# A change to a kernel

A Trainium2 kernel in Tile for eight cores. Each change is traced through the code before it is run; then its result is given, and at the end why.

## The inputs

From the reference program:

~~~python
D_MODEL = 1024
BATCH = 1
SEQ = 1024
DEPTH = 1
CHUNK = 64
HEAD_DIM = 64
RWKV_WIDTH = D_MODEL // 2
ATT_WIDTH = D_MODEL - RWKV_WIDTH
MIX_WIDTH = RWKV_WIDTH + ATT_WIDTH
RWKV_HEADS = RWKV_WIDTH // HEAD_DIM
ATT_HEADS = ATT_WIDTH // HEAD_DIM
KV_HEADS = 2
GROUP = ATT_HEADS // KV_HEADS
KV_WIDTH = KV_HEADS * HEAD_DIM
WINDOW = 128
WINDOW_CHUNKS = WINDOW // CHUNK
DECAY_LORA = 32
ICLR_LORA = 32
VALUE_LORA = 32
GATE_LORA = 96
D_FF = 2816
CONV_WIDTH = 3
N_ATT_COLS = ATT_WIDTH + 2 * KV_WIDTH
N_RWKV_COLS0 = 3 * RWKV_WIDTH + DECAY_LORA + ICLR_LORA + GATE_LORA
N_RWKV_COLS = N_RWKV_COLS0 + VALUE_LORA
N_IN0 = N_ATT_COLS + N_RWKV_COLS0
N_IN = N_ATT_COLS + N_RWKV_COLS
RMS_EPS = 1e-6
LNX_EPS = 64e-5
NEG_INF = -1e30
kernel_name = "hybrid_rwkv7_swa_sink_convffn_adaln"
~~~

The reference program's inputs, by name, type and shape, before any split over the cores:

~~~text
x: bfloat16 [1, 1024, 1024]
c: bfloat16 [1, 1024]
ada_w: bfloat16 [1, 1024, 6144]
ada_b: bfloat16 [1, 6144]
norm_mix_g: bfloat16 [1, 1024]
norm_ffn_g: bfloat16 [1, 1024]
w_in0: bfloat16 [1024, 2464]
w_in: bfloat16 [0, 1024, 2496]
shift_mu0: bfloat16 [1696]
shift_mu: bfloat16 [0, 1728]
rwkv_w0: bfloat16 [1, 512]
rwkv_w_up: bfloat16 [1, 32, 512]
rwkv_a0: bfloat16 [1, 512]
rwkv_a_up: bfloat16 [1, 32, 512]
rwkv_v0: bfloat16 [0, 512]
rwkv_v_up: bfloat16 [0, 32, 512]
rwkv_g_up: bfloat16 [1, 96, 512]
rwkv_k_k: bfloat16 [1, 512]
rwkv_k_a: bfloat16 [1, 512]
rwkv_r_k: bfloat16 [1, 8, 64]
rwkv_lnx_g: bfloat16 [1, 512]
rwkv_lnx_b: bfloat16 [1, 512]
attn_q_gain: bfloat16 [1, 64]
attn_k_gain: bfloat16 [1, 64]
attn_sinks: bfloat16 [1, 8]
w_out: bfloat16 [1, 1024, 1024]
ffn_w_up: bfloat16 [1, 1024, 5632]
ffn_conv_w: bfloat16 [1, 3, 5632]
ffn_conv_b: bfloat16 [1, 5632]
ffn_w_down: bfloat16 [1, 2816, 1024]
~~~

## The kernel

This version passes the check below. Parts that the changes do not touch are left out, as marked.

~~~python
import math
import ml_dtypes
import numpy as np
import concourse.bass as bass
import concourse.tile as tile
from concourse import mybir
from concourse.libnrt import logical_to_physical_core_id
from concourse.replica_groups import PhysicalAddress, get_dma_mask_from_physical
BF = mybir.dt.bfloat16
F32 = mybir.dt.float32
U8 = mybir.dt.uint8
ACT = mybir.ActivationFunctionType
OP = mybir.AluOpType
GROUPS = [list(range(8))]
E05 = math.exp(-0.5)
REF = 32.0 * E05
NEG = -1e30
def input_shard_spec():
    s = ("core_a", "core_b", "hbm")
    return {
        "x": (None, s, None),
        "ada_w": (None, None, s),
# ... lines 23 to 33 left out
    }
def _consts():
    eye = np.eye(128, dtype=np.float32)
    blk = np.kron(np.eye(2, dtype=np.float32), np.ones((64, 64), np.float32))
# ... lines 38 to 54 left out
def kernel(tc, ins, outs):
    nc = tc.nc
    V, A, G, T, SP = nc.vector, nc.scalar, nc.gpsimd, nc.tensor, nc.sync
# ... lines 58 to 66 left out
    with es:
# ... lines 68 to 70 left out
        def after(a, b, kind=mybir.DependencyClass.Sync):
            tc.add_manual_dep(a.ins, b.ins.name, mybir.DependencyInfo(kind, mybir.DependencyReason.DATA), reason="order")
        NOSYNC = mybir.DependencyClass.NoSync
        def bank(dt=F32):
            return ps.tile([128, 512 if dt == F32 else 1024], dt, name="b", tag="b")
        def abank(dt=F32):
            return ps.tile([128, 512 if dt == F32 else 1024], dt, name="a", tag="a", bufs=2)
        def cbank(dt=F32):
            return ps.tile([128, 512 if dt == F32 else 1024], dt, name="c", tag="c", bufs=1)
        def gbank(dt=F32):
            return ps.tile([128, 512 if dt == F32 else 1024], dt, name="g", tag="g", bufs=1)
# ... lines 82 to 85 left out
        adaw = pep.tile([128, 8, 768], BF, name="adaw")
        wr = pep.tile([128, 8, 3, 64], BF, name="wr")
        xall = pep.tile([128, 4, 8, 256], BF, name="xall")
        xs = pep.tile([128, 1024], BF, name="xs")
        xsT = pep.tile([128, 8, 128], BF, name="xsT")
        junk = pep.tile([128, 1024], BF, name="junk")
        wl = pep.tile([128, 8, 160], BF, name="wl")
        hown = pep.tile([128, 8, 192], BF, name="hown")
        wa = pep.tile([128, 8, 768], BF, name="wa")
        hT = pep.tile([128, 8, 1088], BF, name="hT")
        xo = p1p.tile([128, 1024], BF, name="xo")
        SP.dma_start(out=xo[:], in_=x[0])
        crow = p1p.tile([16, 128], BF, name="crow")
        A.dma_start(out=crow[0:8, :], in_=ins["c"][0, :].rearrange("(k p) -> k p", p=128))
        A.dma_start(out=crow[8:16, :], in_=ins["norm_mix_g"][0, :].rearrange("(k p) -> k p", p=128))
        adav = ins["ada_w"][0].rearrange("(k p) n -> p k n", p=128)
        cons = keep.tile([128, 576], BF, name="cons")
        A.dma_start(out=cons[:], in_=cst_d[:])
        adab = p1p.tile([6, 128], BF, name="adab")
        A.dma_start(out=adab[:], in_=ins["ada_b"][0, :].rearrange("(j p) -> j p", p=128))
# ... lines 106 to 108 left out
        SP.dma_start(out=wl[:, :, 0:64], in_=wv[:, :, 2304:2368])
        for m in (1, 0, 2):
            SP.dma_start(out=wr[:, :, m, :], in_=wv[:, :, bass.ds(pid * 64 + (768 + 512 * m), 64)])
        NR = 8
        prow = p1p.tile([NR, 128], BF, name="prow")
        V.memset(prow[:], 0.0)
        def dup(eng, row, ap, prow=prow):
            return eng.dma_start(out=prow[row:row + 1, :].rearrange("o (t c) -> o t c", t=2),
                          in_=ap.unsqueeze(0).unsqueeze(0).to_broadcast([1, 2, 64]))
        mu = ins["shift_mu0"]
        R_W0, R_A0, R_KK, R_MR, R_MK, R_MV, R_ML, R_MG = range(8)
        R_KA, R_RK, R_LG, R_LB, R_QG, R_KG = range(6)
        prow2 = p1p.tile([6, 128], BF, name="prow2")
        G.dma_start(out=prow[R_MR:R_MR + 3, :].rearrange("m (t c) -> m t c", t=2),
                    in_=mu[0:1536].rearrange("(m c) -> m c", m=3)[:, bass.ds(pid * 64, 64)].unsqueeze(1).to_broadcast([3, 2, 64]))
        dup(G, R_ML, mu[1536:1600])
        G.dma_start(out=prow[R_MG:R_MG + 1, 0:96], in_=mu[1600:1696].unsqueeze(0))
# ... lines 126 to 128 left out
        lup = p1p.tile([128, 2, 64], BF, name="lup")
        V.memset(lup[0:64], 0.0)
        G.dma_start(out=lup[0:32, 0, :], in_=ins["rwkv_w_up"][0])
        G.dma_start(out=lup[32:64, 1, :], in_=ins["rwkv_a_up"][0])
# ... lines 133 to 135 left out
        ident = cons[:, 0:128]
        oblk = cons[:, 128:256]
# ... lines 138 to 140 left out
        ident32 = keep.tile([128, 128], F32, name="ident32")
        V.tensor_copy(out=ident32[:], in_=ident)
        refp = keep.tile([128, 5], F32, name="refp")
# ... lines 144 to 146 left out
        wb = cbank()
        def warm(n, behind=None):
            for i in range(n):
                t = T.matmul(wb[:], ident, cons[:, 0:512], start=True, stop=True)
                if behind is not None and i == 0:
                    after(t, behind, NOSYNC)
            return t
        pb = abank(BF)
        T.transpose(pb[:, 0:16], crow[:], ident[0:16, 0:16])
        cT = keep.tile([128, 16], F32, name="cT")
        V.tensor_copy(out=cT[:], in_=pb[:, 0:16])
        cth = p1p.tile([128, 8], F32, name="cth")
        A.activation(out=cth[:], in_=cT[:, 0:8], func=ACT.Exp, scale=-1.0)
        V.tensor_scalar(out=cth[:], in0=cth[:], scalar1=1.0, scalar2=None, op0=OP.add)
        V.reciprocal(out=cth[:], in_=cth[:])
        csil = p1p.tile([128, 8], BF, name="csil")
        V.tensor_tensor(out=csil[:], in0=cth[:], in1=cT[:, 0:8], op=OP.mult)
        ss = p1p.tile([128, 1], F32, name="ss")
        A.activation(out=junk[:], in_=xo[:], func=ACT.Square, accum_out=ss[:])
        A.activation(out=ss[:], in_=ss[:], func=ACT.Ln, scale=1.0 / 1024, bias=refp[:, 3:4])
        rst_i = A.activation(out=ss[:], in_=ss[:], func=ACT.Exp, scale=-0.5)
        V.tensor_scalar(out=xs[:], in0=xo[:], scalar1=ss[:, 0:1], scalar2=None, op0=OP.mult)
        pt = bank(BF)
        for k in range(8):
            T.transpose(pt[:, 128 * k:128 * k + 128], xs[:, 128 * k:128 * k + 128], ident)
        V.tensor_copy(out=xsT[:], in_=pt[:].rearrange("p (k t) -> p k t", k=8))
        xoT = keep.tile([128, 8, 130], F32, name="xoT")
        pt = bank(BF)
        for k in range(8):
            T.transpose(pt[:, 128 * k:128 * k + 128], xo[:, 128 * k:128 * k + 128], ident)
        A.copy(out=xoT[:, :, 2:130], in_=pt[:].rearrange("p (k t) -> p k t", k=8))
# ... lines 178 to 182 left out
        m6 = p1p.tile([128, 6], F32, name="m6")
        V.tensor_copy(out=m6[:], in_=pa[:, 0:6])
        pa2 = abank()
        w1_ = warm(2, T.transpose(pa2[0:6, 0:128], m6[:], ident32[:]))
        m6r = keep.tile([6, 128], F32, name="m6r")
# ... lines 188 to 190 left out
        prm = keep.tile([128, 32], F32, name="prm")
        V.tensor_copy(out=prm[:, 0:NR], in_=pp[:, 0:NR])
        def P(i):
            return prm[:, i:i + 1]
        V.tensor_scalar(out=prm[:, 16:21], in0=prm[:, R_MR:R_MG + 1], scalar1=-1.0, scalar2=1.0, op0=OP.mult, op1=OP.add)
        M1 = {R_MR: 16, R_MK: 17, R_MV: 18, R_ML: 19, R_MG: 20}
        V.tensor_scalar(out=prm[:, 21:23], in0=prm[:, R_W0:R_A0 + 1], scalar1=0.5, scalar2=None, op0=OP.mult)
        HW0, HA0 = P(21), P(22)
        mall = keep.tile([48, 128], F32, name="mall")
        with tc.collective(replica_groups=GROUPS, shared_outs=[mall[:], xall[:]], sems=5) as cc:
            def gather(q):
                return cc.remote_dma_broadcast_einops(xall[:, q], xsT[:, 2 * q:2 * q + 2, :].rearrange("p k t -> p (k t)"),
                                                      remote_sem=cc.sems[q], repeat="R p f -> S p R f")
# ... lines 204 to 207 left out
            gather(3)
            cc.wait_inc(cc.sems[4], n, acquire=[mall[:]])
            for q in range(4):
                cc.wait_inc(cc.sems[q], n, acquire=[xall[:, q]])
        warm(9, w1_)
        pm = abank()
        warm(5, T.transpose(pm[:, 0:48], mall[:], ident32[0:48, 0:48]))
        mod = keep.tile([128, 48], F32, name="mod")
        modi = V.tensor_copy(out=mod[:], in_=pm[:, 0:48])
        SH1, SC1, G1, SH2, SC2, G2 = [mod[:, 8 * s:8 * s + 8] for s in range(6)]
        gs1 = keep.tile([128, 8], F32, name="gs1")
        V.scalar_tensor_tensor(out=gs1[:], in0=SC1, scalar=1.0, in1=cT[:, 8:16], op0=OP.add, op1=OP.mult)
# ... lines 220 to 230 left out
        msk = p1p.tile([128, 1024], U8, name="msk")
        late.append(SP.dma_start(out=msk[:], in_=msk_d[:]))
        late.append(SP.dma_start(out=wa[:], in_=wv[:, :, 0:768]))
        late.append(SP.dma_start(out=wl[:, :, 64:160], in_=wv[:, :, 2368:2464]))
        gup = p1p.tile([96, 64], BF, name="gup")
        late.append(SP.dma_start(out=gup[:], in_=ins["rwkv_g_up"][0]))
        amk = p1p.tile([128, 192], BF, name="amk")
        late.append(SP.dma_start(out=amk[:], in_=am_d[bass.ds(pid, 1), :, :].rearrange("o p c -> p (o c)")))
        snk = p1p.tile([128, 8], BF, name="snk")
        late.append(SP.dma_start(out=snk[:], in_=ins["attn_sinks"][0, :].partition_broadcast(128)))
        wout = wp.tile([128, 8, 1024], BF, name="wout")
        late.append(SP.dma_start(out=wout[:], in_=ins["w_out"][0].rearrange("(k p) n -> p k n", p=128)))
        flg = keep.tile([128, 1], F32, name="flg")
        late.append(SP.dma_start(out=flg[:], in_=fl_d[bass.ds(pid, 1), :, :].rearrange("o p c -> p (o c)")))
        cw = ins["ffn_conv_w"]
        frow = keep.tile([128, 2, 128], BF, name="frow")
        V.memset(frow[:], 0.0)
        late.append(SP.dma_start(out=frow[0:44, 0, :], in_=ins["ffn_conv_b"][0, :].rearrange("(f p) -> f p", p=128)))
        late.append(SP.dma_start(out=frow[64:108, 0, :], in_=cw[0, 0, :].rearrange("(f p) -> f p", p=128)))
        late.append(SP.dma_start(out=frow[0:44, 1, :], in_=cw[0, 1, :].rearrange("(f p) -> f p", p=128)))
        late.append(SP.dma_start(out=frow[64:108, 1, :], in_=cw[0, 2, :].rearrange("(f p) -> f p", p=128)))
        g2row = keep.tile([8, 128], BF, name="g2row")
        late.append(SP.dma_start(out=g2row[:], in_=ins["norm_ffn_g"][0, :].rearrange("(k p) -> k p", p=128)))
# ... lines 254 to 257 left out
        after(V.tensor_copy(out=lup[64:128], in_=lup[0:64]), htm[0], NOSYNC)
        def proj(w_of_k, b, ks):
            for k in ks:
                for h in range(2):
                    pl_ = T.matmul(b[64 * h:64 * h + 64, :], w_of_k(k), hT[:, k, 64 + 512 * h:576 + 512 * h],
                                   start=(k == 0), stop=(k == 7))
            return pl_
# ... lines 265 to 269 left out
        last = [None]
        def shift(b, mi, dt=BF):
            st = p1p.tile([128, 514], BF, name=f"st{mi}", tag="st", bufs=2)
            sti = A.activation(out=st[:, 1:513], in_=b[:], func=ACT.Copy, scale=P(mi))
            if mi == R_MV:
                after(sti, pti, NOSYNC)
            V.memset(st[0:64, 0:1], 0.0)
            V.tensor_copy(out=st[64:128, 0:1], in_=st[0:64, 512:513])
            p = p1p.tile([128, 512], dt, name=f"p{mi}")
            if mi == R_MV:
                return b, st, p
            last[0] = V.scalar_tensor_tensor(out=p[:], in0=b[:], scalar=P(M1[mi]), in1=st[:, 0:512], op0=OP.mult, op1=OP.add)
            return p
        pl = shift(blkr[0], R_ML)
        th = p1p.tile([128, 512], BF, name="th")
        thi = A.activation(out=th[:], in_=pl[:], func=ACT.Tanh)
        pk = shift(blkr[1], R_MK)
        pki = last[0]
        def lora(wi, src):
            b = abank()
            for h in (0, 64):
                T.matmul(b[h:h + 64, :], lup[h:h + 64, wi, :], src[h:h + 64, :], start=True, stop=True)
            return b
# ... lines 293 to 295 left out
        prm2 = keep.tile([128, 16], F32, name="prm2")
        after(V.tensor_copy(out=prm2[:, 0:6], in_=pp2[:, 0:6]), pki, NOSYNC)
        def P2(i):
            return prm2[:, i:i + 1]
        V.tensor_scalar(out=prm2[:, 8:9], in0=P2(R_KA), scalar1=0.5, scalar2=None, op0=OP.mult)
        V.tensor_scalar(out=prm2[:, 9:10], in0=P2(R_KA), scalar1=-0.5, scalar2=1.0, op0=OP.mult, op1=OP.add)
        V.scalar_tensor_tensor(out=prm2[:, 10:11], in0=P2(R_QG), scalar=0.125, in1=P2(R_KG), op0=OP.mult, op1=OP.mult)
        HKA, FKA = P2(8), P2(9)
# ... lines 304 to 306 left out
        tw = p1p.tile([128, 512], F32, name="tw", tag="f0", bufs=1)
        twi = A.activation(out=tw[:], in_=pw[:], func=ACT.Tanh, scale=0.5, bias=HW0)
        V.tensor_scalar(out=tw[:], in0=tw[:], scalar1=-0.5 * E05, scalar2=-0.5 * E05, op0=OP.mult, op1=OP.add)
        ta = p1p.tile([128, 512], BF, name="ta")
        tai = A.activation(out=ta[:], in_=pal[:], func=ACT.Tanh, scale=0.5, bias=HA0)
        rset = p1p.tile([128, 512], BF, name="rset")
        V.memset(rset[:], 1.0)
        V.memset(rset[:].rearrange("p (c t) -> p c t", c=8)[:, :, 0:1], 0.0)
        cum = p1p.tile([128, 512], F32, name="cum", tag="f1", bufs=1)
        V.tensor_tensor_scan(out=cum[:], data0=rset[:], data1=tw[:], initial=0.0, op0=OP.mult, op1=OP.add)
        kkr = p1p.tile([128, 512], BF, name="kkr")
        V.tensor_scalar(out=kkr[:], in0=pk[:], scalar1=P(R_KK), scalar2=None, op0=OP.mult)
        ksq = p1p.tile([128, 512], BF, name="ksq")
        G.tensor_tensor(out=ksq[:], in0=kkr[:], in1=kkr[:], op=OP.mult)
        pn = bank()
        T.matmul(pn[:], oblk, ksq[:], start=True, stop=True)
        Pt = p1p.tile([128, 8, 68], BF, name="Pt")
        G.memset(Pt[:, :, 3:4], math.exp(REF))
        cum8 = cum[:].rearrange("p (c t) -> p c t", c=8)
        Pc = p1p.tile([128, 8], F32, name="Pc")
        iP = p1p.tile([128, 512], BF, name="iP")
        log_set = A.preload_act_table_set("natural_log_exp_and_others")
        rn = p1p.tile([128, 512], F32, name="rn", tag="f2", bufs=1)
        lni = A.activation(out=rn[:], in_=pn[:], func=ACT.Ln)
        A.activation(out=iP[:], in_=cum[:], func=ACT.Exp, scale=-1.0, bias=refp[:, 1:2])
        A.activation(out=rn[:], in_=rn[:], func=ACT.Exp, scale=-1.0)
        A.activation(out=Pt[:, :, 4:68], in_=cum8, func=ACT.Exp, bias=refp[:, 0:1])
# ... lines 334 to 338 left out
        AR = p1p.tile([128, 2, 512], BF, name="AR")
        s8 = lambda t: t[:].rearrange("p (c t) -> p c t", c=8)
        nega = p1p.tile([128, 512], BF, name="nega")
        V.tensor_scalar(out=nega[:], in0=ta[:], scalar1=-0.5, scalar2=-0.5, op0=OP.mult, op1=OP.add)
        bt = p1p.tile([128, 512], BF, name="bt")
        V.tensor_tensor(out=nega[:], in0=nega[:], in1=kkr[:], op=OP.mult)
        V.tensor_tensor(out=nega[:], in0=nega[:], in1=iP[:], op=OP.mult)
        V.tensor_tensor(out=AR[:, 0, :].rearrange("p (c t) -> p c t", c=8), in0=s8(kkr), in1=Pt[:, :, 3:67], op=OP.mult)
        V.scalar_tensor_tensor(out=bt[:], in0=rn[:], scalar=1e24, in1=nega[:], op0=OP.min, op1=OP.mult)
        V.tensor_tensor(out=AR[:, 1, :].rearrange("p (c t) -> p c t", c=8), in0=s8(pr), in1=Pt[:, :, 4:68], op=OP.mult)
        k2 = p1p.tile([128, 512], BF, name="k2")
        ta2 = p1p.tile([128, 512], BF, name="ta2")
        G.tensor_scalar(out=ta2[:], in0=ta[:], scalar1=HKA, scalar2=FKA, op0=OP.mult, op1=OP.add)
        G.tensor_tensor(out=k2[:], in0=pk[:], in1=ta2[:], op=OP.mult)
        kt = p1p.tile([128, 512], BF, name="kt")
        kti = G.tensor_tensor(out=kt[:], in0=k2[:], in1=iP[:], op=OP.mult)
        rk = p1p.tile([128, 512], BF, name="rk")
        after(G.tensor_tensor(out=rk[:], in0=pr[:], in1=k2[:], op=OP.mult), kti, NOSYNC)
# ... lines 357 to 370 left out
        Q = [slice(0, 64), slice(64, 128)]
        GB = p1p.tile([128, 8, 2, 64], BF, name="GB")
        GK = p1p.tile([128, 8, 2, 64], BF, name="GK")
        M0 = p1p.tile([128, 8, 64], BF, name="M0")
# ... lines 375 to 395 left out
        V.scalar_tensor_tensor(out=pv[:], in0=pvb[:], scalar=P(M1[R_MV]), in1=pvs[:, 0:512], op0=OP.mult, op1=OP.add)
        def incl():
            for h in range(2):
                V.copy_predicated(out=GB[:, 4 * h:4 * h + 4, 1, :], mask=mk14[:, :, 1, :],
                                  data=bs[h][:].rearrange("p (c a t) -> p c a t", c=4, a=2)[:, :, 1, :])
        TM = p1p.tile([128, 8, 3, 64], BF, name="TM")
        X = p1p.tile([128, 8, 128], BF, name="X")
        def time_major(h):
            b = cbank(BF)
            for cl in range(4):
                t1 = slice(128 * cl, 128 * cl + 128)
                for n, src in enumerate((AR[Q[h], 0, t1], bt[Q[h], t1], kt[Q[h], t1], pv[Q[h], t1])):
                    o = 256 * cl + 64 * n
                    T.transpose(b[:, o:o + 64], src, ident[Q[h], Q[h]])
            src = b[:].rearrange("p (c n t) -> p c n t", c=4, n=4)
            A.copy(out=X[:, 4 * h:4 * h + 4, 0:64], in_=src[:, :, 0, :])
            A.copy(out=TM[:, 4 * h:4 * h + 4, :, :], in_=src[:, :, 1:4, :])
        qT = p1p.tile([128, 4, 128], BF, name="qT")
        A.copy(out=qT[:], in_=bq[:].rearrange("p (a t) -> p a t", a=4))
        asq = p1p.tile([128, 704], BF, name="asq")
        A.activation(out=asq[:, 0:512], in_=bq[:], func=ACT.Square)
        A.activation(out=asq[:, 512:704], in_=bkv[:, 0:192], func=ACT.Square)
        va = p1p.tile([96, 128], BF, name="va")
        vb = p1p.tile([96, 128], BF, name="vb")
# ... lines 420 to 424 left out
        gst = p1p.tile([96, 128], BF, name="gst")
        A.activation(out=gst[:], in_=bgo[0:96, 0:128], func=ACT.Copy, scale=prm[0:96, R_MG:R_MG + 1])
        gl = p1p.tile([96, 128], F32, name="gl")
# ... lines 428 to 430 left out
        gso = p1p.tile([96, 128], BF, name="gso")
        A.activation(out=gso[:], in_=gl[:], func=ACT.Exp, scale=-1.0)
        gall = p1p.tile([96, 8, 128], BF, name="gall")
        with tc.collective(replica_groups=GROUPS, shared_outs=[gall[:]], sems=1) as cc:
            n_ = cc.remote_dma_broadcast_einops(gall[:], gso[:], remote_sem=cc.sems[0], repeat="R p f -> S p R f")
            cc.wait_inc(cc.sems[0], n_, acquire=[gall[:]])
        ban = abank()
        for a in range(4):
            T.matmul(ban[:, 2 * a:2 * a + 2], asq[:, 128 * a:128 * a + 128], oblk[:, ::64], start=True, stop=True)
        T.matmul(ban[:, 8:200], oblk, asq[:, 512:704], start=True, stop=True)
        an = p1p.tile([128, 200], F32, name="an")
        A.activation(out=an[:], in_=ban[:, 0:200], func=ACT.Ln, scale=1.0 / 64, bias=refp[:, 3:4])
        A.activation(out=an[:], in_=an[:], func=ACT.Exp, scale=-0.5)
        MR = p1p.tile([128, 8, 3, 64], BF, name="MR", tag="MR", bufs=2)
        inv0 = V.tensor_tensor(out=MR[:, :, 2, :], in0=GB[:, :, 0, :], in1=i64.unsqueeze(1).to_broadcast([128, 8, 64]), op=OP.add)
        def square(h, m, mt, dst, both=True):
            b = bank()
            for _, cl, e in hsubs(h):
                c = 4 * h + cl
                T.matmul(b[Q[e], 128 * cl:128 * cl + 64], mt(Q[e], c), m(Q[e], c), start=True, stop=True)
                if both:
                    T.matmul(b[Q[e], 128 * cl + 64:128 * cl + 128], m(Q[e], c), mt(Q[e], c), start=True, stop=True)
            ev = A.copy if h == 0 else V.tensor_copy
            n_ = 2 if both else 1
            ev(out=dst[:, 4 * h:4 * h + 4, 0:n_, :], in_=b[:].rearrange("p (c a t) -> p c a t", c=4, a=2)[:, :, 0:n_, :])
# ... lines 456 to 458 left out
        for h in range(2):
            time_major(h)
        def akv():
            b = cbank()
            for h, cl, e in subs:
                c = 4 * h + cl
                T.matmul(b[Q[e], 64 * c:64 * c + 64], GK[Q[e], c, 0, :], TM[Q[e], c, 2, :], start=True, stop=True)
            A.copy(out=X[:, :, 64:128], in_=b[:].rearrange("p (c t) -> p c t", c=8))
        def mat1(dst, src, h):
            b = cbank()
            for _, cl, e in hsubs(h):
                T.matmul(b[Q[e], 128 * cl:128 * cl + 128], src[Q[h], tsl(cl, e)], AR[Q[h], :, tsl(cl, e)],
                         start=True, stop=True)
            V.copy_predicated(out=dst[:, 4 * h:4 * h + 4, :, :].rearrange("p c a t -> p c (a t)"), mask=mk1,
                              data=b[:].rearrange("p (c t) -> p c t", c=4))
        nsnk = p1p.tile([128, 8], F32, name="nsnk")
        after(V.tensor_scalar(out=nsnk[:], in0=snk[:], scalar1=-1.0, scalar2=None, op0=OP.mult), inv0, NOSYNC)
        mx = p1p.tile([128, 8], F32, name="mx")
        nmx = p1p.tile([128, 8], F32, name="nmx")
        den = p1p.tile([128, 8], F32, name="den")
        es_ = p1p.tile([128, 8], F32, name="es_")
        prb = p1p.tile([128, 8, 192], BF, name="prb")
        def scores(a):
            for b_ in range(2):
                s = slice(64 * b_, 64 * b_ + 64)
# ... lines 484 to 503 left out
        for n in range(1, 6):
# ... lines 505 to 508 left out
            if n == 4:
                akv()
                kT = p1p.tile([128, 2, 192], BF, name="kT")
# ... lines 512 to 519 left out
            Mn = p1p.tile([128, 8, 3, 64], BF, name="MR", tag="MR", bufs=2)
# ... lines 521 to 535 left out
            MR = Mn
        Xc = p1p.tile([128, 8, 128], BF, name="Xc")
# ... lines 538 to 546 left out
        GT = p1p.tile([128, 8, 64], BF, name="GT")
        HZ = p1p.tile([128, 8, 2, 64], F32, name="HZ")
# ... lines 549 to 568 left out
        Z = p1p.tile([128, 8, 2, 64], BF, name="Z")
# ... lines 570 to 572 left out
        ZE = p1p.tile([128, 2, 2, 64], BF, name="ZE")
        ET = p1p.tile([128, 64], BF, name="ET")
        SS = p1p.tile([128, 2, 64], BF, name="SS")
        QT = p1p.tile([128, 8, 64], BF, name="QT")
        y1 = p1p.tile([128, 512], F32, name="y1", tag="f0", bufs=1)
        W = p1p.tile([128, 512], BF, name="W")
        def step(i):
            b = bank()
            p = slice(0, 64) if i == 7 else slice(0, 128)
            for h in range(1 if i == 7 else 2):
                T.matmul(b[Q[h], 0:128], GT[Q[h], i, :], Z[Q[h], i, :, :], start=True, stop=True)
            V.scalar_tensor_tensor(out=ZE[p, i // 4, :, :] if i % 4 == 3 else Z[p, i + 1, :, :],
                                   in0=b[p, 0:128].rearrange("p (a t) -> p a t", a=2),
                                   scalar=Pc[p, i:i + 1], in1=HZ[p, i, :, :], op0=OP.mult, op1=OP.add)
        def qt(e):
            b = cbank()
            for h in range(2):
# ... lines 590 to 616 left out
        V.tensor_tensor(out=SS[Q[1], 0, :], in0=b[Q[0], 0:64], in1=ZE[Q[0], 1, 1, :], op=OP.add)
        A.copy(out=W[:, 256:512], in_=bw[:, 256:512])
        A.copy(out=W[Q[1], 0:256], in_=bw[Q[1], 0:256])
        T.matmul(b[Q[1], 0:64], ET[Q[1], :], SS[Q[1], 0, :], start=True, stop=True)
        V.tensor_tensor(out=SS[Q[1], 1, :], in0=b[Q[1], 0:64], in1=ZE[Q[1], 0, 1, :], op=OP.add)
        by = bank()
        for h in range(2):
            for i in range(8):
                o = slice(64 * i, 64 * i + 64)
                T.matmul(by[Q[h], o], Z[Q[h], i, 1, :], QT[Q[h], i, :], start=True, stop=(h == 0 and i < 4))
                if h == 0 and i >= 4:
                    T.matmul(by[Q[0], o], ZE[Q[0], 0, 1, :], W[Q[0], o], start=False, stop=True)
                elif h:
                    T.matmul(by[Q[1], o], SS[Q[1], i // 4, :], W[Q[1], o], start=False, stop=True)
        yb = p1p.tile([128, 512], BF, name="yb")
        V.tensor_tensor(out=yb[:], in0=by[:], in1=y1[:], op=OP.add)
        bc = bank()
        T.matmul(bc[:], cmat, yb[:], start=True, stop=True)
        ysq = p1p.tile([128, 512], BF, name="ysq")
        A.activation(out=ysq[:], in_=bc[:], func=ACT.Square, scale=0.125)
        bv = bank()
        T.matmul(bv[:], oblk, ysq[:], start=True, stop=True)
        rv = p1p.tile([128, 512], F32, name="rv", tag="f1", bufs=1)
        A.activation(out=rv[:], in_=bv[:], func=ACT.Ln, bias=refp[:, 2:3])
        rvb = p1p.tile([128, 512], BF, name="rvb")
        A.activation(out=rvb[:], in_=rv[:], func=ACT.Exp, scale=-0.5)
        b1, b2 = abank(BF), abank(BF)
        for i in range(8):
            T.transpose(b1[0:96, 128 * i:128 * i + 128], prb[:, i, 0:96], ident)
            T.transpose(b2[0:96, 128 * i:128 * i + 128], prb[:, i, 96:192], ident)
        pa_ = p1p.tile([96, 8, 128], BF, name="pa_")
        pb_ = p1p.tile([96, 8, 128], BF, name="pb_")
        A.copy(out=pa_[:], in_=b1[0:96, :].rearrange("p (i t) -> p i t", i=8))
        V.tensor_copy(out=pb_[:], in_=b2[0:96, :].rearrange("p (i t) -> p i t", i=8))
        bo = abank()
        for i in range(8):
            kv, g = i // 4, i
            s = slice(64 * (i % 2), 64 * (i % 2) + 64)
            o = slice(128 * (i // 2), 128 * (i // 2) + 128)
            T.matmul(bo[s, o], va[:, 64 * kv:64 * kv + 64], pa_[:, g, :], start=True, stop=False)
            T.matmul(bo[s, o], vb[:, 64 * kv:64 * kv + 64], pb_[:, g, :], start=False, stop=True)
        oT = keep.tile([128, 4, 130], BF, name="oT")
        V.tensor_copy(out=oT[:, :, 2:130], in_=bo[:].rearrange("p (a t) -> p a t", a=4))
# ... lines 660 to 662 left out
        sgl = p1p.tile([128, 512], BF, name="sgl")
# ... lines 664 to 666 left out
        bon = p1p.tile([128, 512], BF, name="bon")
        V.tensor_tensor(out=bon[:], in0=bb[:], in1=pv[:], op=OP.mult)
        V.scalar_tensor_tensor(out=bon[:], in0=bon[:], scalar=P2(R_LB), in1=bg[:], op0=OP.add, op1=OP.mult)
        z = p1p.tile([128, 512], BF, name="z")
        V.tensor_tensor(out=z[:], in0=bc[:], in1=sgl[:], op=OP.mult)
        V.tensor_tensor(out=z[:], in0=z[:], in1=rvb[:], op=OP.mult)
        ysend = keep.tile([64, 8, 130], BF, name="ysend")
# ... lines 674 to 678 left out
        pe.__exit__(None, None, None)
        w1 = es.enter_context(tc.sbuf_pool(name="w1", bufs=1, side="right", reuse_waits="tile"))
        NFT = 22
        NU1, ND1 = 8, 4
# ... lines 683 to 685 left out
        def load_up(pool, behind=None):
            q = len(wup)
            t = pool.tile([128, 8, 2, 256], BF, name=f"wup{q}")
            for g in range(2):
                d = SP.dma_start(out=t[:, :, g, :], in_=wuv[:, :, g, 256 * q:256 * q + 256])
                if behind:
                    after(d, behind)
            wup.append(t)
        def load_dn(pool, behind=None):
            q = len(wdn)
            t = pool.tile([128, 2, 1024], BF, name=f"wdn{q}")
            d = SP.dma_start(out=t[:], in_=wdv[:, 2 * q:2 * q + 2, :])
            if behind:
                after(d, behind)
            wdn.append(t)
        for q in range(NU1 - 1):
            load_up(w1)
        oH = keep.tile([128, 12, 2], BF, name="oH")
        V.tensor_copy(out=oH[:, 0:4, :], in_=oT[:, :, 128:130])
        V.tensor_copy(out=oH[:, 4:12, :], in_=xoT[:, :, 128:130])
        oall = keep.tile([128, 8, 24], BF, name="oall")
        with tc.collective(replica_groups=GROUPS, shared_outs=[oall[:]], sems=1) as cc:
            (s1,) = cc.sems
            n = cc.remote_dma_broadcast_einops(oall[:], oH[:].rearrange("p a t -> p (a t)"), remote_sem=s1,
                                               repeat="R p f -> S p R f")
            cc.wait_inc(s1, n, acquire=[oall[:]])
        prev_ = oall[:, bass.ds((pid + 7) % 8, 1), :].rearrange("p o (a t) -> p (o a) t", a=12)
        V.tensor_copy(out=oT[:, :, 0:2], in_=prev_[:, 0:4, :])
        V.tensor_copy(out=xoT[:, :, 0:2], in_=prev_[:, 4:12, :])
        pt = bank(BF)
        for i in range(2):
            T.transpose(pt[:, 128 * i:128 * i + 128], frow[:, i, :], ident)
        T.transpose(pt[:, 256:264], g2row[:], ident[0:8, 0:8])
        fpm = keep.tile([128, 264], F32, name="fpm")
        V.tensor_copy(out=fpm[:], in_=pt[:, 0:264])
        CB = lambda f: fpm[:, f:f + 1]
        CW = lambda j, f: fpm[:, (64, 128, 192)[j] + f:(64, 128, 192)[j] + f + 1]
        gs2 = keep.tile([128, 8], F32, name="gs2")
        V.scalar_tensor_tensor(out=gs2[:], in0=SC2, scalar=1.0, in1=fpm[:, 256:264], op0=OP.add, op1=OP.mult)
        yall = keep.tile([64, 8, 130], BF, name="yall")
        with tc.collective(replica_groups=GROUPS, shared_outs=[yall[:]], sems=1) as cc:
            (s2,) = cc.sems
            n = cc.remote_dma_broadcast_einops(yall[:], ysend[:], remote_sem=s2, rearrange="R p S f -> S p R f")
            cc.wait_inc(s2, n, acquire=[yall[:]])
        for m in range(8):
            b = abank()
            for k in range(4):
                o_last = T.matmul(b[:, 0:130], wout[:, 4 + k, 128 * m:128 * m + 128], oT[:, k, :], start=(k == 0), stop=(k == 3))
            V.scalar_tensor_tensor(out=xoT[:, m, :], in0=b[:, 0:130], scalar=G1[:, m:m + 1], in1=xoT[:, m, :],
                                   op0=OP.mult, op1=OP.add)
        wb = cbank()
        warm(5, o_last)
        yT = keep.tile([128, 4, 130], BF, name="yT")
        yv = yall[:].rearrange("p (a b) f -> p b a f", b=2)
        yti = V.tensor_copy(out=yT[0:64], in_=yv[:, 0])
        V.tensor_copy(out=yT[64:128], in_=yv[:, 1])
        p1.__exit__(None, None, None)
        load_up(w1, yti)
        w2 = es.enter_context(tc.sbuf_pool(name="w2", bufs=1, reuse_waits="tile"))
        while len(wup) < 11:
            load_up(w2, yti)
        for q in range(ND1):
            load_dn(w1, yti)
        while len(wdn) < 11:
            load_dn(w2, yti)
        p2 = es.enter_context(tc.sbuf_pool(name="p2", bufs=1, reuse_waits="tile"))
        xm = p2.tile([128, 8, 130], F32, name="xm")
        bms = abank()
        ring = [0]
        def ubank():
            ring[0] += 1
            return (bank, bank, bank, bank, gbank)[ring[0] % 5]()
        for m in range(8):
            b = bank()
            for k in range(4):
                T.matmul(b[:, 0:130], wout[:, k, 128 * m:128 * m + 128], yT[:, k, :], start=(k == 0), stop=(k == 3))
            V.scalar_tensor_tensor(out=xm[:, m, :], in0=b[:, 0:130], scalar=G1[:, m:m + 1], in1=xoT[:, m, :],
                                   op0=OP.mult, op1=OP.add)
            xq = p2.tile([128, 130], BF, name="xq", tag="xq", bufs=3)
            A.activation(out=xq[:], in_=xm[:, m, :], func=ACT.Square)
            bml = T.matmul(bms[:, 0:130], ones, xq[:], start=(m == 0), stop=(m == 7))
        wb = cbank()
        warm(8, bml)
        rs = p2.tile([128, 130], F32, name="rs")
        A.activation(out=rs[:], in_=bms[:, 0:130], func=ACT.Ln, scale=1.0 / 1024, bias=refp[:, 3:4])
        A.activation(out=rs[:], in_=rs[:], func=ACT.Exp, scale=-0.5)
        h2 = p2.tile([128, 8, 130], BF, name="h2")
        sh2f = keep.tile([128, 8], F32, name="sh2f")
        after(V.tensor_scalar(out=sh2f[:], in0=SH2, scalar1=flg[:, 0:1], scalar2=None, op0=OP.mult), yti, NOSYNC)
        V.tensor_scalar(out=rs[:, 0:2], in0=rs[:, 0:2], scalar1=flg[:, 0:1], scalar2=None, op0=OP.mult)
        xn2 = p2.tile([128, 8, 130], F32, name="xn2")
        for m in range(8):
            V.scalar_tensor_tensor(out=xn2[:, m, :], in0=xm[:, m, :], scalar=gs2[:, m:m + 1], in1=rs[:],
                                   op0=OP.mult, op1=OP.mult)
            h2i = A.activation(out=h2[:, m, 2:130], in_=xn2[:, m, 2:130], func=ACT.Identity, bias=SH2[:, m:m + 1])
            G.tensor_scalar(out=h2[:, m, 0:2], in0=xn2[:, m, 0:2], scalar1=sh2f[:, m:m + 1], scalar2=None, op0=OP.add)
        after(A.preload_act_table_set("silu_and_others"), h2i, NOSYNC)
        gT = p2.tile([128, NFT, 128], BF, name="gT")
        for f in range(NFT):
            acc = []
            for g in range(2):
                b = ubank()
                for k in range(8):
                    T.matmul(b[:, 0:130], wup[f // 2][:, k, g, 128 * (f % 2):128 * (f % 2) + 128], h2[:, k, :], start=(k == 0), stop=(k == 7))
                fi = 22 * g + f
                t = p2.tile([128, 128], F32, name=f"t{g}", tag=f"t{g}", bufs=3)
                A.activation(out=t[:], in_=b[:, 2:130], func=ACT.Identity, scale=CW(2, fi), bias=CB(fi))
                V.scalar_tensor_tensor(out=t[:], in0=b[:, 1:129], scalar=CW(1, fi), in1=t[:], op0=OP.mult, op1=OP.add)
                V.scalar_tensor_tensor(out=t[:], in0=b[:, 0:128], scalar=CW(0, fi), in1=t[:], op0=OP.mult, op1=OP.add)
                acc.append(t)
            sl = p2.tile([128, 128], F32, name="sl", tag="sl", bufs=3)
            A.activation(out=sl[:], in_=acc[0][:], func=ACT.Silu)
            G.tensor_tensor(out=gT[:, f, :], in0=sl[:], in1=acc[1][:], op=OP.mult)
        xf = p2.tile([128, 8, 128], BF, name="xf")
        osb = p2.tile([128, 1024], BF, name="osb")
        pieces = []
        PIECES = ((0, 3), (3, 5), (5, 7), (7, 8))
        for lo_, hi in PIECES:
            n_ = 128 * (hi - lo_)
            pt = bank(BF)
            for m in range(lo_, hi):
                b = (abank, abank, cbank)[m % 3]()
                for f in range(NFT):
                    T.matmul(b[:, 0:128], wdn[f // 2][:, f % 2, 128 * m:128 * m + 128], gT[:, f, :], start=(f == 0), stop=(f == NFT - 1))
                V.scalar_tensor_tensor(out=xf[:, m, :], in0=b[:, 0:128], scalar=G2[:, m:m + 1], in1=xm[:, m, 2:130],
                                       op0=OP.mult, op1=OP.add)
                T.transpose(pt[:, 128 * (m - lo_):128 * (m - lo_) + 128], xf[:, m, :], ident)
            piece = p2.tile([128, n_], BF, name=f"piece{lo_}")
            A.copy(out=piece[:], in_=pt[:, 0:n_])
            pieces.append(piece)
        got = [p2.tile([128, 8, 128 * (hi - lo_)], BF, name=f"got{lo_}") for lo_, hi in PIECES]
        with tc.collective(replica_groups=GROUPS, shared_outs=[g[:] for g in got], sems=len(PIECES)) as cc:
            for arm in tc.SwitchCoreId([mybir.EngineType.Pool, mybir.EngineType.SP], n=128):
                rank = arm.logical % 8
                chip = [PhysicalAddress.from_phys(logical_to_physical_core_id(arm.logical - rank + r)) for r in range(8)]
                masks = [get_dma_mask_from_physical(c.phys, chip[0].phys) for c in chip]
                for q, (lo_, hi) in enumerate(PIECES):
                    cc.remote_dma(got[q][:, rank, :], pieces[q][:], remote_sem=cc.sems[q], pid=chip[0].pnc,
                                  routing_id=chip[0].rid, dma_engine_mask=masks[rank])
                if rank == 0:
                    for q, (lo_, hi) in enumerate(PIECES):
                        cc.wait_inc(cc.sems[q], sum(m.bit_count() for m in masks), acquire=[got[q][:]])
                        SP.dma_start(out=out[0].rearrange("(r p) d -> p r d", p=128)[:, :, 128 * lo_:128 * hi], in_=got[q][:])
~~~

## The check

Each version is built for the chip and then run in the instruction-level simulator with its race detector on. The run must end, and the outputs must be finite and agree with the reference within bounds. A version can fail by a data race, a semaphore race, a deadlock, NaN or inf, wrong values, a read of memory that it has not written, or a refusal by the build. The simulator fills memory that was never written with NaN and refuses most reads of bytes that still belong to an earlier tile. Tile gives a tile its slot at its first write; tiles of one tag take their slots in the order in which the code first writes them, while other ready work may be reordered; a deadlock over slots is found when the kernel is built.

## Change 1, to the kernel above

~~~diff
--- before.py
+++ after.py
@@ -635,7 +635,7 @@
         ysq = p1p.tile([128, 512], BF, name="ysq")
         A.activation(out=ysq[:], in_=bc[:], func=ACT.Square, scale=0.125)
         bv = bank()
-        T.matmul(bv[:], oblk, ysq[:], start=True, stop=True)
+        gnl = T.matmul(bv[:], oblk, ysq[:], start=True, stop=True)
         rv = p1p.tile([128, 512], F32, name="rv", tag="f1", bufs=1)
         A.activation(out=rv[:], in_=bv[:], func=ACT.Ln, bias=refp[:, 2:3])
         rvb = p1p.tile([128, 512], BF, name="rvb")
@@ -710,8 +710,8 @@
                                                repeat="R p f -> S p R f")
             cc.wait_inc(s1, n, acquire=[oall[:]])
         prev_ = oall[:, bass.ds((pid + 7) % 8, 1), :].rearrange("p o (a t) -> p (o a) t", a=12)
-        V.tensor_copy(out=oT[:, :, 0:2], in_=prev_[:, 0:4, :])
-        V.tensor_copy(out=xoT[:, :, 0:2], in_=prev_[:, 4:12, :])
+        G.tensor_copy(out=oT[:, :, 0:2], in_=prev_[:, 0:4, :])
+        G.tensor_copy(out=xoT[:, :, 0:2], in_=prev_[:, 4:12, :])
         pt = bank(BF)
         for i in range(2):
             T.transpose(pt[:, 128 * i:128 * i + 128], frow[:, i, :], ident)
@@ -727,12 +727,13 @@
             (s2,) = cc.sems
             n = cc.remote_dma_broadcast_einops(yall[:], ysend[:], remote_sem=s2, rearrange="R p S f -> S p R f")
             cc.wait_inc(s2, n, acquire=[yall[:]])
+        ob = [bank() for _ in range(3)]
+        mixo = [ob[m // 3][:, 130 * (m % 3):130 * (m % 3) + 130] for m in range(8)]
         for m in range(8):
-            b = abank()
             for k in range(4):
-                o_last = T.matmul(b[:, 0:130], wout[:, 4 + k, 128 * m:128 * m + 128], oT[:, k, :], start=(k == 0), stop=(k == 3))
-            V.scalar_tensor_tensor(out=xoT[:, m, :], in0=b[:, 0:130], scalar=G1[:, m:m + 1], in1=xoT[:, m, :],
-                                   op0=OP.mult, op1=OP.add)
+                o_last = T.matmul(mixo[m], wout[:, 4 + k, 128 * m:128 * m + 128], oT[:, k, :], start=(k == 0), stop=False)
+                if m == 0 and k == 0:
+                    after(o_last, gnl, NOSYNC)
         wb = cbank()
         warm(5, o_last)
         yT = keep.tile([128, 4, 130], BF, name="yT")
@@ -740,35 +741,31 @@
         yti = V.tensor_copy(out=yT[0:64], in_=yv[:, 0])
         V.tensor_copy(out=yT[64:128], in_=yv[:, 1])
         p1.__exit__(None, None, None)
-        load_up(w1, yti)
         w2 = es.enter_context(tc.sbuf_pool(name="w2", bufs=1, reuse_waits="tile"))
-        while len(wup) < 11:
-            load_up(w2, yti)
-        for q in range(ND1):
-            load_dn(w1, yti)
-        while len(wdn) < 11:
-            load_dn(w2, yti)
+        for what in "dddduddudduddud":
+            if what == "u":
+                load_up(w1 if len(wup) < NU1 else w2, yti)
+            else:
+                load_dn(w1 if len(wdn) < ND1 else w2, yti)
         p2 = es.enter_context(tc.sbuf_pool(name="p2", bufs=1, reuse_waits="tile"))
+        mhalf = p2.tile([128, 130], F32, name="mhalf")
+        G.memset(mhalf[:], -0.5)
         xm = p2.tile([128, 8, 130], F32, name="xm")
         bms = abank()
-        ring = [0]
-        def ubank():
-            ring[0] += 1
-            return (bank, bank, bank, bank, gbank)[ring[0] % 5]()
         for m in range(8):
-            b = bank()
             for k in range(4):
-                T.matmul(b[:, 0:130], wout[:, k, 128 * m:128 * m + 128], yT[:, k, :], start=(k == 0), stop=(k == 3))
-            V.scalar_tensor_tensor(out=xm[:, m, :], in0=b[:, 0:130], scalar=G1[:, m:m + 1], in1=xoT[:, m, :],
+                T.matmul(mixo[m], wout[:, k, 128 * m:128 * m + 128], yT[:, k, :], start=False, stop=(k == 3))
+            V.scalar_tensor_tensor(out=xm[:, m, :], in0=mixo[m], scalar=G1[:, m:m + 1], in1=xoT[:, m, :],
                                    op0=OP.mult, op1=OP.add)
             xq = p2.tile([128, 130], BF, name="xq", tag="xq", bufs=3)
-            A.activation(out=xq[:], in_=xm[:, m, :], func=ACT.Square)
+            xql = A.activation(out=xq[:], in_=xm[:, m, :], func=ACT.Square)
             bml = T.matmul(bms[:, 0:130], ones, xq[:], start=(m == 0), stop=(m == 7))
         wb = cbank()
         warm(8, bml)
         rs = p2.tile([128, 130], F32, name="rs")
-        A.activation(out=rs[:], in_=bms[:, 0:130], func=ACT.Ln, scale=1.0 / 1024, bias=refp[:, 3:4])
-        A.activation(out=rs[:], in_=rs[:], func=ACT.Exp, scale=-0.5)
+        after(A.preload_act_table_set("silu_and_others"), xql, NOSYNC)
+        V.tensor_scalar(out=rs[:], in0=bms[:, 0:130], scalar1=1.0 / 1024, scalar2=1e-6, op0=OP.mult, op1=OP.add)
+        G.tensor_tensor(out=rs[:], in0=rs[:], in1=mhalf[:], op=OP.pow)
         h2 = p2.tile([128, 8, 130], BF, name="h2")
         sh2f = keep.tile([128, 8], F32, name="sh2f")
         after(V.tensor_scalar(out=sh2f[:], in0=SH2, scalar1=flg[:, 0:1], scalar2=None, op0=OP.mult), yti, NOSYNC)
@@ -777,16 +774,19 @@
         for m in range(8):
             V.scalar_tensor_tensor(out=xn2[:, m, :], in0=xm[:, m, :], scalar=gs2[:, m:m + 1], in1=rs[:],
                                    op0=OP.mult, op1=OP.mult)
-            h2i = A.activation(out=h2[:, m, 2:130], in_=xn2[:, m, 2:130], func=ACT.Identity, bias=SH2[:, m:m + 1])
+            A.activation(out=h2[:, m, 2:130], in_=xn2[:, m, 2:130], func=ACT.Identity, bias=SH2[:, m:m + 1])
             G.tensor_scalar(out=h2[:, m, 0:2], in0=xn2[:, m, 0:2], scalar1=sh2f[:, m:m + 1], scalar2=None, op0=OP.add)
-        after(A.preload_act_table_set("silu_and_others"), h2i, NOSYNC)
         gT = p2.tile([128, NFT, 128], BF, name="gT")
-        for f in range(NFT):
+        ring = [0]
+        def ubank():
+            ring[0] += 1
+            return (bank, abank, bank, bank, abank, bank, gbank)[ring[0] % 7]()
+        def up_mm(b, f, g, k):
+            T.matmul(b[:, 0:130], wup[f // 2][:, k, g, 128 * (f % 2):128 * (f % 2) + 128], h2[:, k, :], start=(k == 0), stop=(k == 7))
+        def up_act(bs, f):
             acc = []
             for g in range(2):
-                b = ubank()
-                for k in range(8):
-                    T.matmul(b[:, 0:130], wup[f // 2][:, k, g, 128 * (f % 2):128 * (f % 2) + 128], h2[:, k, :], start=(k == 0), stop=(k == 7))
+                b = bs[g]
                 fi = 22 * g + f
                 t = p2.tile([128, 128], F32, name=f"t{g}", tag=f"t{g}", bufs=3)
                 A.activation(out=t[:], in_=b[:, 2:130], func=ACT.Identity, scale=CW(2, fi), bias=CB(fi))
@@ -796,33 +796,59 @@
             sl = p2.tile([128, 128], F32, name="sl", tag="sl", bufs=3)
             A.activation(out=sl[:], in_=acc[0][:], func=ACT.Silu)
             G.tensor_tensor(out=gT[:, f, :], in0=sl[:], in1=acc[1][:], op=OP.mult)
+        def down_mm(o, m, f, t=slice(0, 128)):
+            return T.matmul(o, wdn[f // 2][:, f % 2, 128 * m:128 * m + 128], gT[:, f, t], start=(f == 0), stop=(f == NFT - 1))
+        FIRST, LAG = 3, 5
+        bd = cbank()
+        bs = [[ubank(), ubank()] for _ in range(FIRST)]
+        for k in range(8):
+            for f in range(FIRST):
+                for g in range(2):
+                    up_mm(bs[f][g], f, g, k)
+        for f in range(FIRST):
+            up_act(bs[f], f)
+        for f in range(FIRST, NFT + LAG):
+            if f < NFT:
+                b2_ = []
+                for g in range(2):
+                    b2_.append(ubank())
+                    for k in range(8):
+                        up_mm(b2_[g], f, g, k)
+                up_act(b2_, f)
+            if f >= LAG:
+                for m in range(4):
+                    down_mm(bd[:, 128 * m:128 * m + 128], m, f - LAG)
         xf = p2.tile([128, 8, 128], BF, name="xf")
         osb = p2.tile([128, 1024], BF, name="osb")
         pieces = []
-        PIECES = ((0, 3), (3, 5), (5, 7), (7, 8))
-        for lo_, hi in PIECES:
+        PIECES = ((0, 4, 0, 128), (4, 6, 0, 128), (6, 8, 0, 64), (6, 8, 64, 128))
+        for lo_, hi, r0, r1 in PIECES:
+            rows = slice(r0, r1)
             n_ = 128 * (hi - lo_)
             pt = bank(BF)
             for m in range(lo_, hi):
-                b = (abank, abank, cbank)[m % 3]()
-                for f in range(NFT):
-                    T.matmul(b[:, 0:128], wdn[f // 2][:, f % 2, 128 * m:128 * m + 128], gT[:, f, :], start=(f == 0), stop=(f == NFT - 1))
-                V.scalar_tensor_tensor(out=xf[:, m, :], in0=b[:, 0:128], scalar=G2[:, m:m + 1], in1=xm[:, m, 2:130],
+                if m < 4:
+                    o = bd[:, 128 * m:128 * m + 128]
+                else:
+                    o = (abank, gbank)[m % 2]()[:, 0:r1 - r0]
+                    for f in range(NFT):
+                        down_mm(o, m, f, rows)
+                V.scalar_tensor_tensor(out=xf[:, m, rows], in0=o, scalar=G2[:, m:m + 1], in1=xm[:, m, 2 + r0:2 + r1],
                                        op0=OP.mult, op1=OP.add)
-                T.transpose(pt[:, 128 * (m - lo_):128 * (m - lo_) + 128], xf[:, m, :], ident)
-            piece = p2.tile([128, n_], BF, name=f"piece{lo_}")
-            A.copy(out=piece[:], in_=pt[:, 0:n_])
+                T.transpose(pt[0:r1 - r0, 128 * (m - lo_):128 * (m - lo_) + 128], xf[:, m, rows], ident)
+            piece = p2.tile([r1 - r0, n_], BF, name=f"piece{lo_}_{r0}")
+            A.copy(out=piece[:], in_=pt[0:r1 - r0, 0:n_])
             pieces.append(piece)
-        got = [p2.tile([128, 8, 128 * (hi - lo_)], BF, name=f"got{lo_}") for lo_, hi in PIECES]
+        got = [p2.tile([r1 - r0, 8, 128 * (hi - lo_)], BF, name=f"got{lo_}_{r0}") for lo_, hi, r0, r1 in PIECES]
         with tc.collective(replica_groups=GROUPS, shared_outs=[g[:] for g in got], sems=len(PIECES)) as cc:
             for arm in tc.SwitchCoreId([mybir.EngineType.Pool, mybir.EngineType.SP], n=128):
                 rank = arm.logical % 8
                 chip = [PhysicalAddress.from_phys(logical_to_physical_core_id(arm.logical - rank + r)) for r in range(8)]
                 masks = [get_dma_mask_from_physical(c.phys, chip[0].phys) for c in chip]
-                for q, (lo_, hi) in enumerate(PIECES):
+                for q, (lo_, hi, r0, r1) in enumerate(PIECES):
                     cc.remote_dma(got[q][:, rank, :], pieces[q][:], remote_sem=cc.sems[q], pid=chip[0].pnc,
                                   routing_id=chip[0].rid, dma_engine_mask=masks[rank])
                 if rank == 0:
-                    for q, (lo_, hi) in enumerate(PIECES):
+                    for q, (lo_, hi, r0, r1) in enumerate(PIECES):
                         cc.wait_inc(cc.sems[q], sum(m.bit_count() for m in masks), acquire=[got[q][:]])
-                        SP.dma_start(out=out[0].rearrange("(r p) d -> p r d", p=128)[:, :, 128 * lo_:128 * hi], in_=got[q][:])
+                        SP.dma_start(out=out[0].rearrange("(r p) d -> p r d", p=128)[r0:r1, :, 128 * lo_:128 * hi], in_=got[q][:])
~~~

### Trace

1. Hunks in order.
- `gnl` names the matmul into `bv`.
- The two halo copies into `oT` and `xoT` move from V to G.
- The attention half of the output projection now goes into `ob`, three tag "b" banks with up to three 130-column regions each, `stop=False`. It has a NOSYNC edge on `gnl`. The per-m update of `xoT` is removed.
- Weight loads follow the string "dddduddudduddud".
- `mhalf` is new in p2, and `ubank` moves down.
- The second half of the projection continues in `mixo[m]` with `start=False`.
- `rs` now comes from V and a G `pow`, with the Silu table load earlier.
- The up projection is split into `up_mm` and `up_act`. Down products for m 0..3 interleave in one tag "c" bank, `bd`.
- PIECES becomes four tuples with row ranges. `piece` and `got` change shape.

2. Halo copies on G: do they touch PSUM? `prev_` is a view of `oall`, an SBUF tile, and `oT` and `xoT` are SBUF. `cc.wait_inc(s1, n, acquire=[oall[:]])` precedes the reads. The operands are legal, and Tile orders the G writes before the T and V readers.

3. Weight string: it holds 4 "u" and 11 "d". `wup` has 7 tiles, so the first "u" goes to w1 (7 < 8) and the other three to w2, making 11. `wdn` puts 4 in w1 and 7 in w2. The counts match `wup[f // 2]` and `wdn[f // 2]` for f up to 21. All 15 loads wait on `yti`. This closes.

4. PSUM slots: tags "a" 2, "c" 1 and "g" 1 are printed, so at most 4 of the 8 banks remain for "b". Does `ob` starve anything? No `bank()` is first written between `ob` and the last read of `mixo[7]`. The first six `ubank()` calls give a, b, b, a, b, g, and `bms` is released by the V read that feeds `rs`. `bd` takes "c" after the second `wb`, and no later `cbank()` appears. No slot cycle shows.

5. Written bits in `ob`: m=0, 1, 2 share `ob[0]` at columns 0, 130 and 260, 1560 bytes of 2048. Each runs `start=(k == 0), stop=False`. By the Trainium skill's PSUM page, a starting matmul clears the bits of the whole 2 KiB bank on the quadrants it writes, not only those of its own columns. So m=1, k=0 clears the bits of m=0, and m=2, k=0 clears those of m=0 and m=1. In the second loop m=0, k=0 has `start=False` and meets clear bits, so it overwrites the attention partial sum. Then k=1..3 accumulate. Only m=2, 5 and 7, the last start in each bank, keep both halves. The values for m=0, 1, 3, 4, 6 lose their attention half.

6. The same question for `bd`: at f=0 the calls m=0, 1, 2, 3 each start in one bank. After m=3 only its own columns have set bits. At f=1, m=0, 1, 2 overwrite their f=0 products; a middle trip f=10 adds normally; f=21 ends the sums. One of 22 terms is lost for m=0..2. This is a second fault of the same kind. For m=4..7 each call has its own bank, so those are sound.

7. `rs`: V reads one PSUM input and writes SBUF, and G reads `rs` and `mhalf`, both SBUF. `mhalf` is filled by `G.memset` first. The Trainium skill does not say whether G takes `pow`; nothing is concluded from it.

8. Last pieces: rows 0..63 and 64..127 of `xf[:, m, rows]` transpose to `pt[0:64, ...]`. The `piece` tiles are [64, 256], and `got` is [64, 8, 256]. The output slice `[r0:r1, :, 768:1024]` matches. Semaphores number four, one per piece, each waited on for its own sum. This closes.

9. Space: p2 grows, so can the live total be formed? While p2 is open, keep, wp, w1 and w2 are open too. p1 and pe have exited.
- Weights: 11 × 8192 = 90112 for `wup`, 11 × 4096 = 45056 for `wdn`; together 135168.
- wp: `wout` 8 × 1024 × 2 = 16384.
- keep, printed tiles, rounded to 32 bytes: `cons` 1152, `ident32` 512, `refp` 32, `xoT` 4160, `cT` 64, `prm` 128, `mall` 512, `m6r` 512, `mod` 192, `gs1` 32, `flg` 32, `frow` 512, `g2row` 256, `prm2` 64, `oT` 1040, `ysend` 2080, `oH` 64, `oall` 384, `fpm` 1056, `gs2` 32, `yall` 2080, `yT` 1040, `sh2f` 32: about 15970.
- p2 before, without the never-written `osb`: `xm` 4160, `xq` 864, `rs` 544, `h2` 2080, `xn2` 4160, `gT` 5632, `t0` and `t1` 3072, `sl` 1536, `xf` 2048, pieces 2048, `got` 16384: 42528.

The total before is about 210050.

10. p2 after: `got` is 8192 + 4096 + 4096 + 4096 = 20480, because a 64-partition tile still takes its bytes on every partition. Pieces are 1024 + 512 + 512 + 512 = 2560, and `mhalf` is 544. The growth is 4096 + 512 + 544 = 5152, making about 215200. The Trainium skill's SBUF page gives about 208 KiB per partition after the descriptor scratch, 212992 bytes. The old version fits with nearly 3 KiB to spare, or under 1 KiB if `osb` takes a slot. The new one is over by about 2.2 KiB, or 4.2 KiB with `osb`.

11. Can any part of that overlap? `wout` is read by the second projection loop while p2 is open, and `oT`, `xoT` and `yT` sit in keep. The p2 tiles have separate tags, and no printed line closes w1, w2 or p2 before `got`. Unprinted lines could only add keep tiles or tiles of the other open pools; the openings of keep and wp are left out, so the exact limit is not shown.

12. Weighing: the space excess is met at build, before any value is computed. The cleared written bits of steps 5 and 6 would still be a fault on every schedule if the limit turned out larger than 208 KiB. The forecast is a refusal by the build for lack of SBUF, with the fault of steps 5 and 6 as the next most likely cause of failure.

Verdict before the run: the build refuses it (chance of passing: 6 in 100).

### Result

The version was refused by the build.

~~~text
ValueError: Not enough space for pool "p2" with 48.5625 kb per partition, max_allocated=0 in MemoryType.SB. There was 44.21875 kb per partition left
Pool allocated at kernel.py:848
~~~

## Why change 1 failed

Another version passed the same check. Against the failing version (the hunks that bear on the fault; 4 others are left out):

~~~diff
--- before.py
+++ after.py
@@ -817,9 +821,12 @@
                 up_act(b2_, f)
             if f >= LAG:
                 for m in range(4):
-                    down_mm(bd[:, 128 * m:128 * m + 128], m, f - LAG)
+                    d = down_mm(bd[:, 128 * m:128 * m + 128], m, f - LAG, first=(m == 0), last=(m == 3))
+                    if f == LAG and m == 0:
+                        d0 = d
+                    elif f == LAG:
+                        after(d, d0, NOSYNC)
         xf = p2.tile([128, 8, 128], BF, name="xf")
-        osb = p2.tile([128, 1024], BF, name="osb")
         pieces = []
         PIECES = ((0, 4, 0, 128), (4, 6, 0, 128), (6, 8, 0, 64), (6, 8, 64, 128))
         for lo_, hi, r0, r1 in PIECES:
@@ -839,8 +846,9 @@
             piece = p2.tile([r1 - r0, n_], BF, name=f"piece{lo_}_{r0}")
             A.copy(out=piece[:], in_=pt[0:r1 - r0, 0:n_])
             pieces.append(piece)
-        got = [p2.tile([r1 - r0, 8, 128 * (hi - lo_)], BF, name=f"got{lo_}_{r0}") for lo_, hi, r0, r1 in PIECES]
-        with tc.collective(replica_groups=GROUPS, shared_outs=[g[:] for g in got], sems=len(PIECES)) as cc:
+        whole = {lo_: p2.tile([128, 8, 128 * (hi - lo_)], BF, name=f"got{lo_}") for lo_, hi, r0, r1 in PIECES if r0 == 0}
+        got = [whole[lo_][r0:r1] for lo_, hi, r0, r1 in PIECES]
+        with tc.collective(replica_groups=GROUPS, shared_outs=[g[:] for g in whole.values()], sems=len(PIECES)) as cc:
             for arm in tc.SwitchCoreId([mybir.EngineType.Pool, mybir.EngineType.SP], n=128):
                 rank = arm.logical % 8
                 chip = [PhysicalAddress.from_phys(logical_to_physical_core_id(arm.logical - rank + r)) for r in range(8)]
~~~

The rule comes from the message: pool "p2" may not ask for more bytes per partition than remain. It asks for 48.5625 kb, 49728 bytes, and 44.21875 kb, 45280 bytes, remain, so it is 4448 over.

The sum, each tile padded to 32 bytes: `xm` 4160, `xq` 864, `rs` 544, `mhalf` 544, `h2` 2080, `xn2` 4160, `gT` 5632, `t0` and `t1` 3072, `sl` 1536, `xf` 2048, `osb` 2048, pieces 2560, `got` 20480. That is exactly 49728, so the unused `osb` counts. The old pool was 44576 and fitted with 704 to spare.

The change adds 5152. `got` grows by 4096, because `p2.tile([r1 - r0, 8, 128 * (hi - lo_)]...)` makes two 64-partition tiles where one of 128 would hold both, and fewer partitions save no bytes per partition. The pieces add 512 and `mhalf` 544.

The repair drops `osb` (2048) and holds in `whole`, for the last two pieces, one [128, 8, 256] tile whose halves are `whole[lo_][r0:r1]` (4096). That leaves 43584, which fits; neither cut alone is enough (47680 or 45632). This cures the shortage.

On a chip. The build refuses this version, so no program exists and nothing reaches a chip.

The trace in hindsight. The forecast was right, by the right cause. Steps 9 and 10 decided it: the growth of 5152 and the two 64-partition `got` tiles recount exactly. One figure slips: step 9 says it rounds to 32 bytes but leaves `oT` and `yT` at 1040, where the next multiple is 1056, so its keep sum is 32 bytes short; the forecast does not turn on it.

The doubt over `osb` is settled: the message's 48.5625 kb includes it, so the real excess is 4448 bytes, near the trace's "4.2 KiB with `osb`". Step 11's "could only add keep tiles" and the total outside p2 rested partly on left-out lines; the printed 44.21875 kb now supports that total.

The cleared written bits of steps 5 and 6 were not run. They follow from the PSUM skill page, and the passing version gave right values, so it has neither fault; its printed `bd` calls pass a true `first` for m=0 alone, though its `down_mm` and its lines for `ob` are left out. The printed hunks do not settle step 7's open question about `pow`.

To carry over. When a change splits a tile by partition rows or adds a scratch tile to a nearly full SBUF pool, add up the pool in bytes per partition, counting each half at its full free size and also tiles that nothing writes.
